# A change to a kernel

A Trainium2 kernel in raw Bass. Each change is traced through the code before it is run; then its result is given, and at the end why.

## The inputs

From the reference program:

~~~python
D_MODEL = 2048
BATCH = 1
SEQ = 256
DEPTH = 1
DEC_BATCH = 8
DEC_SEQ = 4
PAST_LEN = 2048
PAGE_SIZE = 128
HEAD_DIM = 128
N_HEADS_A = 8
N_HEADS_B = 8
N_KV_B = 2
HPG = N_HEADS_B // N_KV_B
D_A = N_HEADS_A * HEAD_DIM
D_B = N_HEADS_B * HEAD_DIM
D_KV_B = N_KV_B * HEAD_DIM
ROPE_DIM = HEAD_DIM // 4
ROPE_THETA = 500000.0
SB_QBLOCK = 128
CMP_LEN = 32
CMP_STRIDE = 16
SLC_BLOCK = 64
N_SELECT = 16
WINDOW = 512
NSA_QBLOCK = 32
WIN_QBLOCK = 128
FORCE_SCORE = 1.0e4
PEER_HEADS = 8
PEER_NKEYS = 128
PEER_N = PEER_NKEYS * PEER_NKEYS
PEER_QDIM = 256
PEER_TOPK = 16
PEER_TBLOCK = 128
ALPHA = (2 * DEPTH) ** 0.25
BETA = (8 * DEPTH) ** -0.25
LN_EPS = 1e-5
IN_SIZES = (D_A, D_A, D_A, D_B, D_KV_B, D_KV_B, D_KV_B, D_KV_B, D_KV_B, D_KV_B, 3 * N_HEADS_B)
VALUE_PARTS = (2, 5, 7, 9)
IN_COLS = 3 * D_A + D_B + 6 * D_KV_B + 3 * N_HEADS_B
kernel_name = "sb_nsa_peer_hybrid_step"
~~~

The reference program's inputs, by name, type and shape:

~~~text
x_prompt: float32 [1, 256, 2048]
x_sample: float32 [8, 4, 2048]
cache_a: float32 [1, 160, 128, 2, 8, 128]
cache_nsa: float32 [1, 160, 128, 4, 2, 128]
state_win: float32 [1, 8, 512, 2, 2, 128]
page_table: int32 [8, 16]
w_in: float32 [1, 2048, 5656]
cmp_pe_k: float32 [1, 32, 128]
cmp_w1_k: float32 [1, 32, 128, 128]
cmp_w2_k: float32 [1, 128, 128]
cmp_pe_v: float32 [1, 32, 128]
cmp_w1_v: float32 [1, 32, 128, 128]
cmp_w2_v: float32 [1, 128, 128]
w_out: float32 [1, 2048, 2048]
ln1_g: float32 [1, 2048]
ln1_b: float32 [1, 2048]
peer_w_query: float32 [1, 2048, 2048]
peer_sub_keys: float32 [1, 2, 128, 128]
peer_u: float32 [1, 16384, 2048]
peer_v: float32 [1, 16384, 2048]
ln2_g: float32 [1, 2048]
ln2_b: float32 [1, 2048]
~~~

## The kernel

This version passes the check below. Parts that the changes do not touch are left out, as marked.

~~~python
from contextlib import ExitStack, contextmanager
import numpy as np
import concourse.bass as bass
from concourse import mybir
F32 = mybir.dt.float32
U32 = mybir.dt.uint32
I32 = mybir.dt.int32
ALU = mybir.AluOpType
ACT = mybir.ActivationFunctionType
AX = mybir.AxisListType
P = 128
DM = 2048
KT = DM // P
NPROMPT = 256
NB, NT = 8, 4
NSMP = NB * NT
T = NPROMPT + NSMP
PAST, PAGE, NPAGE = 2048, 128, 16
HD = 128
NH = 8
NG, HPG = 2, 4
ROPE = 32
SEL_BLOCK, NSEL, NTOP = 64, 33, 16
WIN = 512
NCP = (NPROMPT - 32) // 16 + 1
NCS = (PAST + NT - 32) // 16 + 1
PTOK, PNEW = NPROMPT, NSMP
NGRP = T // NSMP
GROUPS_1 = 5
ROWS_1 = NSMP * (GROUPS_1 - 4)
TOK_1 = P + ROWS_1
ROWS_2 = T - TOK_1
ROWS_P = NPROMPT - TOK_1
# ... lines 34 to 39 left out
SCALE = 1.0 / float(np.sqrt(HD))
ALPHA = 2.0 ** 0.25
EPS = 1e-5
NEG = -1.0e30
# ... lines 44 to 46 left out
QA, KA, VA, QB, KC, VC, KS, VS, KW, VW = 0, 8, 16, 24, 32, 34, 36, 38, 40, 42
NM = 44
ORDER = ([QA + h for h in range(NH)] + [KC, KC + 1, VC, VC + 1] + [KA + h for h in range(NH)] + [VA + h for h in range(NH)]
         + [QB + h for h in range(NH)] + [KS, KS + 1, KW, KW + 1, VS, VS + 1, VW, VW + 1])
ROPED = [[KC, KC + 1], [QB + h for h in range(4)], [QB + h for h in range(4, NH)], [KS, KS + 1, KW, KW + 1]]
# ... lines 52 to 58 stand in the diff
_at = 0
for _name, _n in CONST_COLS.items():
    CONST_AT[_name] = _at
    _at += _n
NCONST = _at
def constants():
    c = np.zeros((P, NCONST), np.float32)
    def put(name, a):
        c[:a.shape[0], CONST_AT[name]:CONST_AT[name] + a.shape[1]] = a
# ... lines 68 to 86 left out
    rows = np.zeros((NSMP, 2, P))
# ... lines 88 to 93 left out
    put("win_add", np.where(np.arange(4)[None, :] <= row_t[:, None], NEG, 0.0))
    q = np.arange(2)[None, :, None] * P + p[:, None, None]
# ... lines 96 to 101 stand in the diff
    put("group", ((p[:, None] // 16 == p[None, :] // 16) & (p[:, None] % NT == p[None, :] % NT)).astype(np.float32))
    s = np.arange(NSEL)
# ... lines 104 to 118 left out
RING = 8
# ... lines 120 to 123 left out
SWAP_AT = {STEP[ms[-1]] + 2: n for n, ms in enumerate(ROPED)}
# ... lines 125 to 130 stand in the diff
TAPS = {taps_tick(kv, i) + piece: (kv, i, piece) for kv in range(2) for i in range(2 * NB) for piece in range(2)}
def item_ticks(after):
# ... lines 133 to 181 left out
    def __init__(self, slots):
        self.slot, self.full, self.used, self.room = {}, {}, {}, {}
        self.n, self.last, self.in_slot = 0, [-1] * slots, [0] * slots
# ... lines 185 to 192 left out
    def __init__(self):
        super().__init__(RING)
        order = []
        for step, m in enumerate(ORDER):
            order.append((("w_in", m), 1))
            for name, at in (("ak", AK_AT), ("av", AV_AT)):
                if step in at:
                    order += [((name, at[step], b4), 2) for b4 in range(4)]
        order += [(("av", i, b4), 2) for i in range(8, 16) for b4 in range(4)]
        order += [(("wo", k), 1) for k in range(16)]
        for key, dmas in order:
            self.add(key, self.n % RING, dmas)
        for k in range(16):
            self.add(("wq", k), k % 4, 1)
class Background(Items):
    def __init__(self):
        super().__init__(4)
        for i in range(4 * NB):
            self.add(("cmp", i // 16, i % 16), 2 + i % 2, 8)
        self.last[0] = self.last[1] = self.n - 1
        k = 0
        for h in range(2):
            for name, count, dmas in (("ks", 8, 8), ("kw", 2, 1), ("vs", 8, 8), ("vw", 2, 1)):
                for i in range(count):
                    self.add((name, h, i), k % 4, dmas)
                    k += 1
        self.attended = self.n
        for name in ("wo", "wq"):
            for i in range(16):
                self.add((name, i), k % 4, 1)
                k += 1
class Chain:
    def __init__(self, eng, sem):
        self.eng, self.sem, self.n, self.loop = eng, sem, 0, None
# ... lines 227 to 231 left out
    def do(self, ins):
        ins.then_inc(self.sem, 1)
        self.n += 1
        self.eng.wait_ge(self.sem, self.value())
    def tell(self, ins, sem, value):
        ins.then_inc(sem, 1)
        self.eng.wait_ge(sem, value)
# ... lines 239 to 247 left out
AT_CONST = 0
AT_SMALL = 2880
AT_H = AT_SMALL + 1344
AT_PROJ = AT_H + 3 * DM
AT_X = AT_PROJ + NM * T
AT_RING = AT_X + KT * T
AT_T = AT_RING + RING * 2048
# ... lines 255 to 257 left out
def hybrid_step(nc, dram, outs):
    stream, later_items = Stream(), Background()
    with ExitStack() as ctx:
        def sem(name):
            return ctx.enter_context(nc.semaphore(name))
        sb = ctx.enter_context(nc.sbuf_tensor("sb", [P, WORDS], F32))
        bank = [ctx.enter_context(nc.psum_tensor(f"bank{i}", [P, 512], F32)) for i in range(8)]
        def words(at, *shape):
            n = int(np.prod(shape))
            v = sb[:, at:at + n]
            if len(shape) == 1:
                return v
            names = " ".join("abcd"[:len(shape)])
            return v.rearrange(f"p ({names}) -> p {names}", **{"abcd"[i]: s for i, s in enumerate(shape)})
        const = {k: words(AT_CONST + a, CONST_COLS[k]) for k, a in CONST_AT.items()}
        ident, ones = const["ident"], const["ones"]
        _small = [AT_SMALL]
        def small(*shape):
            at = _small[0]
            _small[0] += int(np.prod(shape))
            assert _small[0] <= AT_H
# ... lines 279 to 288 stand in the diff
        soft = small(64)
# ... lines 290 to 292 left out
        ln = small(64)
        sub_keys = small(2, P)
        proj = words(AT_PROJ, NM, T)
        x_t = words(AT_X, KT, T)
# ... lines 297 to 303 stand in the diff
        x_pc, e_pc = words(AT_H, 256), words(AT_H + 256, 256)
# ... lines 305 to 344 left out
        v_b = words(AT_H + 2048, 2, 4, P)
        s_pr = [words(at, 2, 2, 2 * P) for at in (AT_H + 3072, AT_T + 6400)]
        p_pr_t = [words(at, 2, 2, 2, P) for at in (AT_H + 4096, AT_T + 7424)]
        p_prc_t = [words(AT_H + 5120 + 256 * k, 2, P) for k in range(2)]
        s_prc = [words(AT_H + 5632 + 32 * k, 2, 16) for k in range(2)]
        pr_max = [words(AT_H + 5696 + 6 * k, 6) for k in range(2)]
        pr_sum = [words(AT_H + 5708 + 6 * k, 6) for k in range(2)]
# ... lines 352 to 355 left out
        SPARSE_BANKS = (bank[2], bank[3]), (bank[6], bank[7])
        STICK_BANKS = (bank[4], bank[5]), (bank[6], bank[7]), (bank[2], bank[3]), (bank[6], bank[7])
        cmp_bank, out_bank = bank[4], bank[5]
        vp_turned, vp_in = sem("vp_turned"), sem("vp_in")
        pb_scored, pb_neg, pb_negc, pb_exp, pb_p, pb_turned, pb_turned_in, pb_cmp_in, pb_pv, pb_out = (sem(n) for n in (
            "pb_scored", "pb_neg", "pb_negc", "pb_exp", "pb_p", "pb_turned", "pb_turned_in", "pb_cmp_in", "pb_pv", "pb_out"))
# ... lines 362 to 368 stand in the diff
        o_a = words(AT_T, 2, 2, 512)
# ... lines 370 to 374 left out
        SPREAD_2 = {246 + k: (8 + k,) for k in range(8)}
# ... lines 376 to 389 stand in the diff
            at = _tail[0]
# ... lines 391 to 416 left out
        vcmp = words(AT_H + 4096, NB, NG * P)
# ... lines 418 to 438 left out
        tok_in, norm_in, sub_in = sem("tok_in"), sem("norm_in"), sem("sub_in")
        wo_evac, ln_mu, ln_sq, ln_var, ln_sd, h_in, h_turned, h_t_in = (sem(n) for n in (
            "wo_evac", "ln_mu", "ln_sq", "ln_var", "ln_sd", "h_in", "h_turned", "h_t_in"))
# ... lines 442 to 450 left out
        v_fresh_in, v_again, saved = sem("v_fresh_in"), sem("v_again"), sem("saved")
# ... lines 452 to 485 left out
        def _(sp):
# ... lines 487 to 528 left out
            def later_pages(key, first, table, chosen=range(8)):
                found = [page(sp, first + j) for j in chosen]
                rows, full = later_room(key)
                for j, pg in zip(chosen, found):
                    sp.dma_start(rows[:, 256 * j:256 * j + 256], table(pg).rearrange("a p n -> (a p) n")).then_inc(full, 16)
            def later_block(key, src):
# ... lines 535 to 540 stand in the diff
                                range(8) if kv == 0 and i < 2 else range(0, 8, 2))
                    if kv and i == 0:
                        sp.wait_ge(later_used, 16)
                        sp.dma_start(w1_one, dram["cmp_w1"][:, 1].rearrange("p (a l) e -> p a l e", a=2)).then_inc(w1_one_in, 16)
# ... lines 545 to 572 left out
        def _(act):
# ... lines 574 to 626 left out
            def values_out():
                for n in range(6):
# ... lines 629 to 636 stand in the diff
                    act.activation(s[:, n // 2, n % 2, 0:nk], s[:, n // 2, n % 2, 0:nk], ACT.Exp, bias=pr_max[u % 2][:, n:n + 1], scale=SCALE,
                                   accum_out=pr_sum[u % 2][:, n:n + 1]).then_inc(pb_exp, 1)
# ... lines 639 to 645 stand in the diff
                                   ).then_inc(pb_turned_in, 1)
            def stick_in(k):
                for j in range(2):
# ... lines 649 to 651 left out
                    act.activation(z_pr[k % 3][:, j], STICK_BANKS[k][j][:, 0:3 * P], ACT.Copy, scale=SCALE).then_inc(pa_z_in, 1)
# ... lines 653 to 672 left out
            stick_in(3)
# ... lines 674 to 682 stand in the diff
                act.activation(o_a[:, 1, c], bank[c][:, :], ACT.Copy).then_inc(o_a_in, 1)
            def norm_square(n, tt, c, junk):
                act.wait_ge(ln_mu, c)
                act.activation(junk[0:n], h_nat[0:n, tt, :], ACT.Square, bias=ln[0:n, 8 + tt:9 + tt],
                               accum_out=ln[0:n, 12 + tt:13 + tt]).then_inc(ln_sq, 1)
# ... lines 688 to 700 left out
            def exp_of_gates(tt, p):
                b = best_s[rows_of[tt], 32 * p:32 * p + 32]
                act.wait_ge(gate_arg, 4 * tt + p + 1)
                act.activation(b, b, ACT.Exp).then_inc(gate_e, 1)
            def gelu_exp16(r):
                act.wait_ge(act_arg, r + 1)
                act.activation(e16, u16, ACT.Exp, scale=-GELU_C).then_inc(act_e, 1)
            def replicate(g, q):
                if g == GROUPS_1 + 2:
# ... lines 710 to 715 stand in the diff
            def score_in(m, tt, count):
                act.wait_ge(s_mm, count)
                own = rows_of[tt]
                act.activation(s_key[tt][own, m, :], bank[5 if (m, tt) == (2, 1) else 2 + m % 2][own, P * tt:P * tt + P], ACT.Copy).then_inc(s_in, 1)
            def first_queries(m):
                act.wait_ge(wq_first, m + 1)
                act.activation(q_t[:, m % 2, 0:P], bank[(0, 5, 1)[m]][:, 0:P], ACT.Copy).then_inc(q_in, 1)
# ... lines 723 to 818 left out
            def background(t):
# ... lines 820 to 824 left out
                if t in CMP_EXP:
# ... lines 826 to 831 stand in the diff
                    pick_sums()
# ... lines 833 to 889 left out
            for t in range(SLOTS_ALL + LAG):
# ... lines 891 to 896 left out
                background(t)
                if LAG - 1 <= t < SLOTS_ALL + LAG - 1:
                    diagonal_of(t - LAG + 1)
                for item in ODD_PAGES.get(t, ()):
                    odd_rows(*item)
            act.activation(ln[:, 40:41], ones[:, 0:1], ACT.Sqrt)
            act.wait_ge(ln_mu, 7)
            act.activation(words(AT_T, 512), end_rows, ACT.Square, bias=ln[:, 34:35], accum_out=ln[:, 35:36]).then_inc(ln_sq, 1)
            act.wait_ge(ln_var, 7)
            act.activation(ln[:, 37:38], ln[:, 36:37], ACT.Sqrt).then_inc(ln_sd, 1)
# ... lines 907 to 910 left out
        def _(pe):
# ... lines 912 to 1001 left out
            def sample_values(i, j, cs=range(2)):
                half, pp = i // 8, i % 8
                if pp % 2 == 0 and j == 0:
                    pe.wait_ge(z_t_in, 4 * half + pp // 2 + 1)
                if pp == 0 and j == 0:
                    if half:
                        pe.wait_ge(proj_evac, 2 + NM)
                    else:
                        pe.wait_ge(new_dve, 3)
                rows = [arrived("av", i, b4) for b4 in range(4)]
                for c in cs:
                    for b4 in range(4):
                        r = slice(32 * b4, 32 * b4 + 32)
                        mm = pe.matmul(bank[(0 if half else 6) + c][r, :], z_t[:, half, 2 * pp + j, r],
                                       rows[b4][:, 1024 * j + 512 * c:1024 * j + 512 * c + 512],
                                       start=(pp == 0 and j == 0), stop=(pp == 7 and j == 1))
                        if j == 1 and c == 1:
                            mm.then_inc(item_used, 1)
# ... lines 1020 to 1083 left out
            for h in range(NH):
# ... lines 1085 to 1130 stand in the diff
                    pe.wait_ge(new_dve, 5)
# ... lines 1132 to 1176 left out
            sample_values(11, 1)
# ... lines 1178 to 1194 stand in the diff
                for c in range(2):
# ... lines 1196 to 1443 left out
            def out_of(i):
# ... lines 1445 to 1457 stand in the diff
                if c == 0:
                    pe.wait_ge(h_in, 6)
# ... lines 1460 to 1496 left out
            def background(t):
                if t in CMP_TURN:
                    taps_turn(*CMP_TURN[t])
                if t in TAPS:
# ... lines 1501 to 1506 stand in the diff
                    pick_group()
# ... lines 1508 to 1581 left out
        def _(dve):
# ... lines 1583 to 1595 left out
            def gate_of_tokens():
                dve.wait_ge(gate_act, 3)
                ch.do(dve.tensor_scalar_add(smp_gate_tok[0:NSMP], gates_e[0:NSMP, 48:72], 1.0))
# ... lines 1599 to 1604 stand in the diff
                    own = gate_tmp[:, h].rearrange("p (h b) -> p h b", b=3)
# ... lines 1606 to 1608 left out
            def pad_queries():
                dve.wait_ge(proj_evac, 2 + NH)
# ... lines 1611 to 1715 left out
            for n in range(2):
                dve.wait_ge(v_turned, n + 1)
                dve.tensor_copy(v_fresh[0:NSMP, 4 * n:4 * n + 4, :],
# ... lines 1719 to 1733 stand in the diff
                    src = SPARSE_BANKS[u % 2][i][:, :].rearrange("p (r k) -> p r k", r=2)[:, :, 0:nk]
# ... lines 1735 to 1757 stand in the diff
                sv = s.rearrange("p h b n -> p (h b) n")[:, :, 0:nk]
# ... lines 1759 to 1771 stand in the diff
                dve.wait_ge(pa_z_in, 2 * k + 2)
                ch.tell(dve.scalar_tensor_tensor(out=e_pr[k % 3], in0=z, scalar=-1.0, in1=z, op0=ALU.mult, op1=ALU.min), pa_neg, k + 1)
            def stick_soft(k):
                sp = sp_pr[k % 3]
# ... lines 1776 to 1812 left out
            stick_out(3)
# ... lines 1814 to 1826 stand in the diff
                    if h % 4 == 0:
                        dve.wait_ge(o_a_t, 2 * half + h // 4 + 1)
                    rows = proj[:, QA + h, PTOK + 16 * half:PTOK + 16 * half + 16].rearrange("p (b t) -> p b t", t=NT)
                    own = bank[4 + 2 * half + h // 4][:, P * (h % 4):P * (h % 4) + P].rearrange("p (b h t) -> p b h t", b=4, h=NH)[:, :, h]
                    dve.tensor_tensor(rows, rows, own, ALU.add).then_inc(mix_a, 1)
            dve.wait_ge(rows_out, 64)
            ch.do(dve.memset(q_pad, 0.0))
            for g in range(NG):
                dst = q_pad[:, :, g, 16 * g:16 * g + 16].rearrange("p b (h t) -> p b h t", t=NT)
                src = proj[:, QB + HPG * g:QB + HPG * g + HPG, PTOK:T].rearrange("p h (b t) -> p b h t", t=NT)
                ch.do(dve.tensor_copy(dst, src))
            for n, m in enumerate((KS, KW)):
# ... lines 1839 to 1846 stand in the diff
            dve.wait_ge(tok_in, 32)
# ... lines 1848 to 1864 left out
            def norm_var(n, tt, c):
                dve.wait_ge(ln_sq, c)
# ... lines 1867 to 1873 stand in the diff
                dve.wait_ge(ln_sd, c)
# ... lines 1875 to 1881 stand in the diff
# ... lines 1882 to 2090 left out
            def second_rows(n):
# ... lines 2092 to 2094 left out
                hh = h_nat[0:ROWS_2, 2, 512 * n:512 * n + 512]
# ... lines 2096 to 2101 stand in the diff
                    cmp_gelu(*CMP_GELU[s])
# ... lines 2103 to 2208 left out
            dve.wait_ge(saved, 1)
            for s in range(SLOTS_ALL):
# ... lines 2211 to 2213 left out
                    collect(COLLECT[s])
                if s >= 18 and s % 16 == 2:
                    act_finish(s // 16 - 1)
                gather_dot(s)
                if s % 16 == 15:
                    act_start(s // 16)
            act_finish(2 * NGRP - 1)
            dve.wait_ge(parts_in, 4)
            dve.wait_ge(norm_copied, 18)
            dve.wait_ge(v_used, SLOTS_ALL)
            ch.tell(dve.scalar_tensor_tensor(out=end_rows, in0=end_rows, scalar=ALPHA, in1=bank[(NGRP - 1) % 2][:, :], op0=ALU.mult, op1=ALU.add,
                                             accum_out=ln[:, 33:34]), group_out, 4 * NGRP - 3)
# ... lines 2226 to 2235 left out
        def _(pool):
# ... lines 2237 to 2249 left out
            pool.dma_start(outs["out_win_v"], dram["win_v"]).then_inc(rows_out, 16)
# ... lines 2251 to 2253 left out
            pool.dma_start(outs["out_a"], proj[:, KA:QB, :]).then_inc(rows_out, 16)
            pool.dma_start(outs["out_n"], proj[:, KC:NM, :]).then_inc(rows_out, 16)
            pool.wait_ge(o_a_t, 4)
            pool.wait_ge(mix_a, 16)
            pool.dma_start(h_nat[:, 0, :], dram["tokens"][0:P]).then_inc(tok_in, 16)
# ... lines 2259 to 2265 stand in the diff
                pool.indirect_dma_start(rows[j % 4], None, dram[table], bass.IndirectOffsetOnAxis(ap=idx, axis=0)).then_inc(full[j % 4], 16)
# ... lines 2267 to 2331 left out
    dram = {k: nc.dram_tensor("in_" + k, a.shape, _mybir.dt.from_np(a.dtype), kind="ExternalInput").ap()
            for k, a in arrays.items()}
# ... lines 2334 to 2350 left out
~~~

## The check

Each version is built for the chip and then run in the instruction-level simulator with its race detector on. The run must end, and the outputs must be finite and agree with the reference within bounds. A version can fail by a data race, a semaphore race, a deadlock, NaN or inf, wrong values, a read of memory that it has not written, or a refusal by the build. The simulator fills memory that was never written with NaN and refuses most reads of bytes that still belong to an earlier tile.

## Change 1, to the kernel above

~~~diff
--- before.py
+++ after.py
@@ -52,7 +52,7 @@
 STEP = {m: step for step, m in enumerate(ORDER)}
 VTILES = list(range(VA, VA + NH)) + [VS, VS + 1, VW, VW + 1]
 CONST_COLS = {"ident": 128, "ones": 128, "new_add": 64, "win_add": 4, "cmp_slc": 33, "group": 128, "lower": NSEL * NSEL,
-              "fold": 32, "iota16": 16,
+              "fold": 32, "iota16": 16, "strip_add": 32, "strip_cmp": 60,
               "suffix": 128, "swap": 128, "strict": 128, "causal": 256, "new_sb": 32, "cmp_add": 30, "cmp_mul": 30,
               "tok_row": 256, "head_row": 8}
 CONST_AT = {}
@@ -96,6 +96,9 @@
     seen = (np.arange(NCP)[None, None, :] * 16 + 31) <= q
     put("cmp_add", np.where(seen, 0.0, NEG).reshape(P, -1))
     put("cmp_mul", seen.astype(np.float32).reshape(P, -1))
+    put("strip_add", np.where(np.arange(32)[None, :] > p[:, None] % 32, NEG, 0.0))
+    at = P + 32 * np.arange(4)[None, :, None] + p[:, None, None] % 32
+    put("strip_cmp", np.where(np.arange(NCP)[None, None, :] * 16 + 31 <= at, 0.0, NEG).reshape(P, -1))
     i, j = np.arange(NCS)[:, None], np.arange(NSEL)[None, :]
     lo, hi = np.maximum(i * 16, j * SEL_BLOCK), np.minimum(i * 16 + 32, (j + 1) * SEL_BLOCK)
     put("cmp_slc", (np.maximum(hi - lo, 0) / 16).astype(np.float32))
@@ -125,6 +128,12 @@
 LAG = 19
 SLOTS_ALL = 32 * NGRP
 TAPS_AT = 10
+FULL_UNITS, EARLY_UNITS, UNITS = 4, 6, 12
+LATE_AT, LATE_STEP = 14, 6
+LATE = {LATE_AT + LATE_STEP * n: EARLY_UNITS + n for n in range(UNITS - EARLY_UNITS)}
+def late_ticks(after):
+    return {t + after: u for t, u in LATE.items()}
+LATE_MASK, LATE_EXP, LATE_NORM, LATE_TURN, LATE_IN, LATE_PV, LATE_OUT = (late_ticks(n) for n in (1, 2, 3, 4, 5, 6, 7))
 def taps_tick(kv, i):
     n = 2 * NB * kv + i
     return TAPS_AT + 5 * n // 2
@@ -279,10 +288,11 @@
             return words(at, *shape)
         prompt_kcmp = small(NG, 16)
         prompt_vcmp = small(NG, P)
+        cmp_pe = small(2, 32)
+        prompt_gate = small(2, 24)
         cmp_w2 = small(2, P)
-        cmp_pe = small(2, 32)
         pe_bias = small(2)
-        prompt_gate = small(2, 24)
+        strip_gate = small(4, NG, 3)
         smp_gate_tok = small(24)
         smp_gate = small(2, 3)
         gate_tmp = small(2, 24)
@@ -297,7 +307,7 @@
         ring = [words(AT_RING + 2048 * s, 2048) for s in range(RING)]
         def mix(kt):
             return proj[:, QA + kt, :] if kt < NH else proj[:, QB + kt - NH, :]
-        smp_mix_t = x_t[:, :, PTOK:T]
+        smp_mix_t = words(AT_X + 2 * DM, KT, NSMP)
         pe_prod = words(AT_H, 8, P)
         pe_quarter = words(AT_H + 1024, 4, P)
         pe_part = words(AT_H + 1536, 2, P)
@@ -362,7 +372,43 @@
         pa_z, pa_z_in, pa_neg, pa_log, pa_sp, pa_g, pa_arg, pa_exp, pa_w, pa_pv, pa_out = (sem(n) for n in (
             "pa_z", "pa_z_in", "pa_neg", "pa_log", "pa_sp", "pa_g", "pa_arg", "pa_exp", "pa_w", "pa_pv", "pa_out"))
         def prompt_unit(u):
-            return u // 4, (u // 2) % 2, 2 * (u % 2)
+            return (u // 2) % 2, 2 * (u % 2)
+        k_late = [[words(AT_PROJ + 5376 + 256 * g, 2 * P) for g in range(NG)], [words(AT_PROJ + 5888, 2 * P), words(AT_X + 2560, 2 * P)]]
+        v_late = words(AT_PROJ + 4352, 2, 4, P)
+        kcmp_late, vcmp_late = words(AT_X + 2816, NG, 16), words(AT_X + 2848, NG, P)
+        mix_2a = words(AT_CONST + CONST_AT["suffix"], NH, ROWS_P)
+        mix_2b = words(AT_CONST + CONST_AT["suffix"] + NH * ROWS_P, NG, ROWS_P // 32, HPG, 32)
+        strip_q, strip_q_in = words(AT_H + 5720, NG, HPG, 32), sem("strip_q_in")
+        def mix_2(kt, own):
+            return mix_2a[:, kt, own:own + 32] if kt < NH else mix_2b[:, (kt - NH) // HPG, own // 32, (kt - NH) % HPG, :]
+        def strip_unit(u):
+            return (u - FULL_UNITS) % 2, (u - FULL_UNITS) // 2
+        def exps_done(u):
+            return 5 * min(u, FULL_UNITS) + 3 * max(u - FULL_UNITS, 0)
+        class Strip:
+            def __init__(self, u):
+                self.g, self.j = strip_unit(u)
+                self.nk = P + 32 * (self.j + 1)
+                g, heads = self.g, slice(QB + HPG * self.g, QB + HPG * self.g + HPG)
+                if self.j == 0:
+                    k = u % 2
+                    self.q, self.out = strip_q[:, g], proj[:, heads, P:P + 32]
+                    self.k = [proj[:, KS + g, 0:self.nk], proj[:, KW + g, 0:self.nk]]
+                    self.v, self.kcmp, self.vcmp = v_b, prompt_kcmp, prompt_vcmp
+                    self.scores = SPARSE_BANKS[k][0]
+                    self.cmp, self.cmp_t, self.pv = cmp_bank[:, 0:NCP], cmp_bank[0:NCP, 0:P], out_bank[:, 0:P]
+                    self.s, self.p_t = s_pr[k][:, 0], p_pr_t[k][:, 0]
+                    self.sc, self.p_ct = s_prc[k][:, 0, 0:NCP], p_prc_t[k][0:NCP, 0]
+                    self.max, self.sum = pr_max[k], pr_sum[k]
+                else:
+                    self.q = self.out = mix_2b[:, g, self.j - 1]
+                    self.k = [k_late[n][g][:, 0:self.nk] for n in range(2)]
+                    self.v, self.kcmp, self.vcmp = v_late, kcmp_late, vcmp_late
+                    self.scores = bank[5]
+                    self.cmp, self.cmp_t, self.pv = bank[6][:, 0:NCP], bank[6][0:NCP, P:2 * P], bank[6][:, 2 * P:3 * P]
+                    self.s, self.p_t = words(AT_X, 2, 2 * P), words(AT_X + 512, 2, 2, P)
+                    self.p_ct, self.sc = words(AT_X + 1024, P)[0:NCP], words(AT_X + 1152, NCP)
+                    self.max, self.sum = words(AT_X + 1168, 6), words(AT_X + 1174, 6)
         z_t = words(AT_T, 2, NPAGE, P)
         z_nat = words(AT_T, 2, NPAGE * P)
         sp_nat, e_nat = words(AT_T + 4096, NPAGE * P), words(AT_T + 6144, NPAGE * P)
@@ -376,14 +422,13 @@
         SPREAD = {**SPREAD_1, **SPREAD_2}
         SPREAD_END = {254: 0, 255: 1}
         h_nat = words(AT_H, 3, DM)
-        h_t = x_t
-        norm = words(AT_PROJ + 2304, 2, DM)
+        h_t = words(AT_X, KT, TOK_1)
+        norm = [words(AT_PROJ + 2304, DM), words(AT_T + 6144, DM)]
         norm_2 = words(AT_PROJ + 2048, 2, DM)
         h_t2 = words(AT_PROJ + 2048, KT, ROWS_2)
-        mix_2 = words(AT_CONST + CONST_AT["suffix"], KT, ROWS_P)
         smp_norm = words(AT_PROJ, 2, DM)
         s_key = [words(AT_PROJ, 16, P), words(AT_H + DM, 16, P), words(AT_PROJ, 16, P)]
-        x_half = [words(AT_X, KT, T)[:, :, P * k:P * k + P] for k in range(2)]
+        x_half = [words(AT_X + DM * k, KT, P) for k in range(2)]
         h_rep0, h_rep1 = words(AT_H + 4096, KT, P), words(AT_PROJ + 2048, KT, P)
         _tail = [AT_PROJ + 6144]
         def tail(*shape):
@@ -535,6 +580,7 @@
                 rows, full = later_room(key)
                 sp.dma_start(rows, src).then_inc(full, 16)
             sp.wait_ge(saved, 1)
+            sp.wait_ge(h_in, 5)
             for kv in range(2):
                 for i in range(2 * NB):
                     later_pages(("cmp", kv, i), 8 * i, lambda pg: dram["nsa_t"][bass.ds(pg, 1), kv],
@@ -629,8 +675,26 @@
                     act.wait_ge(vp_turned, n + 1)
                     dst = (v_a[:, n // 2, 4 * (n % 2):4 * (n % 2) + 4] if n < 4 else v_b[:, n - 4])
                     act.activation(dst, bank[4 + n % 4][:, :].rearrange("p (a b) -> p a b", a=4), ACT.Copy).then_inc(vp_in, 1)
+            def strip_exps(u):
+                c = Strip(u)
+                act.wait_ge(pb_neg, u + 1)
+                for br in range(2):
+                    act.activation(c.s[:, br, 0:c.nk], c.scores[:, 2 * P * br:2 * P * br + c.nk], ACT.Exp, bias=c.max[:, br:br + 1], scale=SCALE,
+                                   accum_out=c.sum[:, 1 + br:2 + br]).then_inc(pb_exp, 1)
+                act.wait_ge(pb_negc, u + 1)
+                act.activation(c.sc, c.sc, ACT.Exp, scale=SCALE, accum_out=c.sum[:, 0:1]).then_inc(pb_exp, 1)
+            def strip_turned_in(u):
+                c = Strip(u)
+                for kt in range(2):
+                    rows = slice(0, P if kt == 0 else c.nk - P)
+                    act.wait_ge(pb_turned, 3 * u + kt + 1)
+                    act.activation(c.p_t[rows, kt], c.scores[rows, 2 * P * kt:2 * P * kt + 2 * P].rearrange("p (a b) -> p a b", a=2), ACT.Copy
+                                   ).then_inc(pb_turned_in, 1)
             def sparse_exps(u):
-                nk = P * (prompt_unit(u)[0] + 1)
+                if u >= FULL_UNITS:
+                    strip_exps(u)
+                    return
+                nk = P
                 s, sc = s_pr[u % 2], s_prc[u % 2]
                 act.wait_ge(pb_neg, u + 1)
                 for n in range(4):
@@ -639,7 +703,10 @@
                 act.wait_ge(pb_negc, u + 1)
                 act.activation(sc[:, :, 0:NCP], sc[:, :, 0:NCP], ACT.Exp, scale=SCALE).then_inc(pb_exp, 1)
             def sparse_turned_in(u):
-                nk = P * (prompt_unit(u)[0] + 1)
+                if u >= FULL_UNITS:
+                    strip_turned_in(u)
+                    return
+                nk = P
                 for br in range(2):
                     act.wait_ge(pb_turned, 3 * u + br + 1)
                     act.activation(p_pr_t[u % 2][:, br].rearrange("p k h n -> p (k h n)")[:, 0:2 * nk], SPARSE_BANKS[u % 2][br][:, 0:2 * nk], ACT.Copy
@@ -674,9 +741,9 @@
             stick_log(3)
             sparse_exps(0)
             stick_exp(3)
-            for u in range(8):
+            for u in range(EARLY_UNITS):
                 sparse_turned_in(u)
-                if u < 7:
+                if u < EARLY_UNITS - 1:
                     sparse_exps(u + 1)
             act.wait_ge(item_used, stream.used["av", 15, 3])
             for c in range(2):
@@ -710,6 +777,8 @@
                     act.wait_ge(later_used, later_items.n)
                 elif g >= 4:
                     act.wait_ge(rep_used, g - 1)
+                elif g == 2:
+                    act.wait_ge(pb_pv, UNITS)
                 tile, own = place(g)
                 src = h_nat[own, tile, :].rearrange("p (a b) -> p a b", a=KT)
                 act.activation(replica(g)[32 * q:32 * q + 32], src, ACT.Copy).then_inc(rep_in, 1)
@@ -826,6 +895,10 @@
                     cmp_exp_of(*CMP_EXP[t])
                 if t in CMP_OUT:
                     cmp_out(*CMP_OUT[t])
+                if t in LATE_EXP:
+                    strip_exps(LATE_EXP[t])
+                if t in LATE_IN:
+                    strip_turned_in(LATE_IN[t])
                 if t == PICK_AT + 4:
                     pick_exps()
                 elif t == PICK_AT + 10:
@@ -1085,46 +1158,89 @@
                 mm = pe.matmul(bank[3][:, NSMP * h:NSMP * h + NSMP], v_fresh[0:NSMP, h, :], z_new[0:NSMP, h, :], start=True, stop=True,
                                skip_group_check=True)
             mm.then_inc(new_pe, 1)
+            def strip_scores(u):
+                c = Strip(u)
+                for br in range(2):
+                    pe.matmul(c.scores[:, 2 * P * br:2 * P * br + c.nk], c.q.rearrange("p h t -> p (h t)"), c.k[br], start=True, stop=True, skip_group_check=True)
+                pe.matmul(c.cmp, c.q.rearrange("p h t -> p (h t)"), c.kcmp[:, c.g, 0:NCP], start=True, stop=True, skip_group_check=True).then_inc(pb_scored, 1)
+            def strip_turned(u):
+                c = Strip(u)
+                pe.wait_ge(pb_p, 2 * u + 2)
+                for kt in range(2):
+                    n = P if kt == 0 else c.nk - P
+                    for br in range(2):
+                        at = 2 * P * kt + P * br
+                        mm = pe.transpose(c.scores[0:n, at:at + P], c.s[:, br, P * kt:P * kt + n], ident)
+                    mm.then_inc(pb_turned, 1)
+            def strip_turned_cmp(u):
+                c = Strip(u)
+                pe.transpose(c.cmp_t, c.sc, ident).then_inc(pb_turned, 1)
+            def strip_values(u):
+                c = Strip(u)
+                pe.wait_ge(pb_turned_in, 2 * u + 2)
+                pe.wait_ge(pb_cmp_in, u + 1)
+                pe.wait_ge(pb_out, u)
+                for kt in range(2):
+                    n = P if kt == 0 else c.nk - P
+                    for br in range(2):
+                        pe.matmul(c.pv, c.v[0:n, kt, 2 * br + c.g, :], c.p_t[0:n, kt, br], start=(kt == 0 and br == 0), stop=False, skip_group_check=True)
+                pe.matmul(c.pv, c.vcmp[0:NCP, c.g, :], c.p_ct, start=False, stop=True, skip_group_check=True).then_inc(pb_pv, 1)
+            def late_scores(u):
+                if u == EARLY_UNITS:
+                    pe.wait_ge(saved, 1)
+                else:
+                    pe.wait_ge(pb_turned_in, 2 * u)
+                    pe.wait_ge(pb_negc, u)
+                strip_scores(u)
             def sparse_scores(u):
-                qt, g, h0 = prompt_unit(u)
-                nk = P * (qt + 1)
                 if u < 2:
                     pe.wait_ge(pa_out, (6, 8)[u])
                 else:
                     pe.wait_ge(pb_turned_in, 2 * (u - 1))
                     pe.wait_ge(pb_cmp_in, u - 1)
+                if u >= FULL_UNITS:
+                    pe.wait_ge(strip_q_in, NG)
+                    strip_scores(u)
+                    return
+                g, h0 = prompt_unit(u)
+                nk = P
                 for i in range(2):
-                    q = proj[:, QB + HPG * g + h0 + i, P * qt:P * qt + P]
+                    q = proj[:, QB + HPG * g + h0 + i, 0:P]
                     bk = SPARSE_BANKS[u % 2][i]
                     pe.matmul(bk[:, 0:nk], q, proj[:, KS + g, 0:nk], start=True, stop=True, skip_group_check=True)
                     pe.matmul(bk[:, 256:256 + nk], q, proj[:, KW + g, 0:nk], start=True, stop=True, skip_group_check=True)
                     mm = pe.matmul(cmp_bank[:, 16 * i:16 * i + NCP], q, prompt_kcmp[:, g, 0:NCP], start=True, stop=True, skip_group_check=True)
                 mm.then_inc(pb_scored, 1)
             def sparse_turned(u):
-                qt = prompt_unit(u)[0]
+                if u >= FULL_UNITS:
+                    strip_turned(u)
+                    return
                 pe.wait_ge(pb_p, 2 * u + 2)
                 for br in range(2):
-                    for kt in range(qt + 1):
-                        for i in range(2):
-                            at = P * (2 * kt + i)
-                            mm = pe.transpose(SPARSE_BANKS[u % 2][br][:, at:at + P], s_pr[u % 2][:, i, br, P * kt:P * kt + P], ident)
+                    for i in range(2):
+                        mm = pe.transpose(SPARSE_BANKS[u % 2][br][:, P * i:P * i + P], s_pr[u % 2][:, i, br, 0:P], ident)
                     mm.then_inc(pb_turned, 1)
             def sparse_turned_cmp(u):
-                if u < 7:
+                if u < EARLY_UNITS - 1:
                     pe.wait_ge(pb_negc, u + 2)
+                if u >= FULL_UNITS:
+                    strip_turned_cmp(u)
+                    return
                 for i in range(2):
                     mm = pe.transpose(cmp_bank[0:NCP, P * i:P * i + P], s_prc[u % 2][:, i, 0:NCP], ident)
                 mm.then_inc(pb_turned, 1)
             def sparse_values(u):
-                qt, g, h0 = prompt_unit(u)
+                if u >= FULL_UNITS:
+                    strip_values(u)
+                    return
+                g, h0 = prompt_unit(u)
                 pe.wait_ge(pb_turned_in, 2 * u + 2)
                 pe.wait_ge(pb_cmp_in, u + 1)
                 if u:
                     pe.wait_ge(pb_out, u)
                 out = out_bank[:, 0:2 * P]
                 for br in range(2):
-                    for kt in range(qt + 1):
-                        pe.matmul(out, v_b[:, kt, 2 * br + g, :], p_pr_t[u % 2][:, br, kt], start=(br == 0 and kt == 0), stop=False)
+                    pe.matmul(out, v_b[:, 0, 2 * br + g, :], p_pr_t[u % 2][:, br, 0], start=(br == 0), stop=False)
                 pe.matmul(out, prompt_vcmp[0:NCP, g, :], p_prc_t[u % 2][0:NCP], start=False, stop=True).then_inc(pb_pv, 1)
             def stick_scores(k):
                 if k == 2:
@@ -1178,17 +1294,16 @@
             stick_values(3)
             sample_values(12, 0)
             sparse_scores(1)
-            for u in range(8):
+            for u in range(EARLY_UNITS):
                 sparse_turned(u)
-                if u < 7:
-                    sample_values((25 + u) // 2, (25 + u) % 2, (0,))
+                sample_values((25 + u) // 2, (25 + u) % 2, (0,))
                 sparse_turned_cmp(u)
-                if u < 7:
-                    sample_values((25 + u) // 2, (25 + u) % 2, (1,))
-                if u < 6:
+                sample_values((25 + u) // 2, (25 + u) % 2, (1,))
+                if u < EARLY_UNITS - 2:
                     sparse_scores(u + 2)
                 sparse_values(u)
-            pe.wait_ge(pb_out, 8)
+            sample_values(15, 1)
+            pe.wait_ge(pb_out, EARLY_UNITS)
             pe.wait_ge(pa_out, 8)
             for half in range(2):
                 pe.wait_ge(o_a_in, 2 * half + 2)
@@ -1445,13 +1560,14 @@
                 n, kq = i // 4, i % 4
                 w = later_arrived(("wo", i)).rearrange("p (k c) -> p k c", k=4)
                 if i == 0:
+                    pe.wait_ge(pb_out, UNITS)
                     pe.wait_ge(mix_nsa, 4)
                     pe.wait_ge(turned_in, 12)
                 for kt in range(4):
                     at = 4 * kq + kt
                     first, last = kq == 0 and kt == 0, kq == 3 and kt == 3
                     for own in range(0, ROWS_2, 32):
-                        rows = mix_2[:, at, own:own + 32] if own < ROWS_P else smp_mix_t[:, at, :]
+                        rows = mix_2(at, own) if own < ROWS_P else smp_mix_t[:, at, :]
                         mm = pe.matmul(bank[2 + n][own:own + 32, :], rows, w[:, kt, :], start=first, stop=last, skip_group_check=True)
                 mm.then_inc(later_used, 1)
             def turn_second(c):
@@ -1501,6 +1617,13 @@
                     taps(*TAPS[t])
                 if t in CMP_SECOND:
                     second(*CMP_SECOND[t])
+                if t in LATE_TURN:
+                    strip_turned(LATE_TURN[t])
+                    strip_turned_cmp(LATE_TURN[t])
+                if t in LATE_PV:
+                    strip_values(LATE_PV[t])
+                if t in LATE:
+                    late_scores(LATE[t])
                 if t == PICK_AT:
                     pick_scores()
                 elif t == PICK_AT + 8:
@@ -1599,6 +1722,10 @@
                 ch.tell(dve.reciprocal(smp_gate_tok[0:NSMP], smp_gate_tok[0:NSMP]), gate_tok, 1)
                 ch.do(dve.tensor_scalar_add(gate_tmp, gates_e[:, 0:48].rearrange("p (a b) -> p a b", a=2), 1.0))
                 ch.do(dve.reciprocal(prompt_gate, gate_tmp))
+                for j in range(4):
+                    own = prompt_gate[32 * j:32 * j + 32, 1].rearrange("p (g h b) -> p g h b", g=NG, h=HPG)
+                    for h in range(HPG):
+                        ch.do(dve.tensor_copy(strip_gate[32 * h:32 * h + 32, j], own[:, :, h, :]))
             def gate_of_rows():
                 dve.wait_ge(gate_rows, 1)
                 for h in range(2):
@@ -1719,15 +1846,48 @@
                                 bank[3 - n][0:NSMP, :].rearrange("p (a b) -> p a b", a=4)).then_inc(v_fresh_in, 1)
             dve.wait_ge(new_pe, 3)
             ch.tell(dve.tensor_copy(proj[:, QA:QA + NH, PTOK:T], bank[3][:, 0:256].rearrange("p (h n) -> p h n", h=NH)), new_dve, 5)
+            for g in range(NG):
+                dve.tensor_copy(strip_q[:, g], proj[:, QB + HPG * g:QB + HPG * g + HPG, P:TOK_1]).then_inc(strip_q_in, 1)
             causal = const["causal"]
             cmp_add = const["cmp_add"].rearrange("p (q n) -> p q n", q=2)
             cmp_mul = const["cmp_mul"].rearrange("p (q n) -> p q n", q=2)
             strict = const["strict"][:, None, None, :].to_broadcast([P, 2, 2, P])
             def diagonal(t):
                 return t.rearrange("p h (a n) -> p h a n", a=3)[:, :, 0:3:2, :]
+            def strip_mask(u):
+                c = Strip(u)
+                dve.wait_ge(pb_scored, u + 1)
+                scores = c.scores.rearrange("p (r k) -> p r k", r=2)
+                diag_keys = scores[:, :, c.nk - 32:c.nk]
+                ch.do(dve.tensor_tensor(diag_keys, diag_keys, const["strip_add"][:, None, :].to_broadcast([P, 2, 32]), ALU.add))
+                ch.do(dve.tensor_reduce(c.max[:, 0:2], scores[:, :, 0:c.nk], AX.X, ALU.max))
+                ch.tell(dve.tensor_scalar(c.max[:, 0:2], c.max[:, 0:2], -SCALE, None, ALU.mult), pb_neg, u + 1)
+                ch.do(dve.tensor_tensor(c.sc, c.cmp, const["strip_cmp"][:, NCP * c.j:NCP * c.j + NCP], ALU.add))
+                ch.do(dve.tensor_reduce(c.max[:, 2:3], c.sc, AX.X, ALU.max))
+                ch.tell(dve.tensor_scalar(c.sc, c.sc, c.max[:, 2:3], None, ALU.subtract), pb_negc, u + 1)
+            def strip_norm(u):
+                c = Strip(u)
+                dve.wait_ge(pb_exp, exps_done(u + 1))
+                f = c.sum[:, 0:3]
+                ch.do(dve.tensor_scalar_max(f, f, 1e-30))
+                ch.do(dve.reciprocal(f, f))
+                ch.do(dve.tensor_tensor(f, f, strip_gate[:, c.j, c.g, :], ALU.mult))
+                s = c.s[:, :, 0:c.nk]
+                ch.tell(dve.tensor_tensor(s, s, c.sum[:, 1:3, None].to_broadcast([P, 2, c.nk]), ALU.mult), pb_p, 2 * u + 1)
+                ch.tell(dve.tensor_scalar(c.sc, c.sc, c.sum[:, 0:1], None, ALU.mult), pb_p, 2 * u + 2)
+            def strip_cmp_in(u):
+                c = Strip(u)
+                dve.wait_ge(pb_turned, 3 * u + 3)
+                dve.tensor_copy(c.p_ct, c.cmp_t).then_inc(pb_cmp_in, 1)
+            def strip_out(u):
+                c = Strip(u)
+                dve.wait_ge(pb_pv, u + 1)
+                ch.tell(dve.tensor_copy(c.out, c.pv.rearrange("p (a b) -> p a b", a=HPG)), pb_out, u + 1)
             def sparse_mask(u):
-                qt, g, h0 = prompt_unit(u)
-                nk = P * (qt + 1)
+                if u >= FULL_UNITS:
+                    strip_mask(u)
+                    return
+                nk = P
                 s, mx = s_pr[u % 2], pr_max[u % 2]
                 dve.wait_ge(pb_scored, u + 1)
                 for i in range(2):
@@ -1735,23 +1895,26 @@
                     ch.do(dve.tensor_tensor(s[:, i, :, 0:nk], src, causal[:, None, 2 * P - nk:].to_broadcast([P, 2, nk]), ALU.add))
                 src = cmp_bank[:, 0:32].rearrange("p (h n) -> p h n", n=16)[:, :, 0:NCP]
                 sc = s_prc[u % 2][:, :, 0:NCP]
-                ch.do(dve.tensor_tensor(sc, src, cmp_add[:, qt, None, :].to_broadcast([P, 2, NCP]), ALU.add))
+                ch.do(dve.tensor_tensor(sc, src, cmp_add[:, 0, None, :].to_broadcast([P, 2, NCP]), ALU.add))
                 ch.do(dve.tensor_reduce(mx[:, 0:4].rearrange("p (a b) -> p a b", a=2), s[:, :, :, 0:nk], AX.X, ALU.max))
                 ch.tell(dve.tensor_scalar(mx[:, 0:4], mx[:, 0:4], -SCALE, None, ALU.mult), pb_neg, u + 1)
                 ch.do(dve.tensor_reduce(mx[:, 4:6], sc, AX.X, ALU.max))
                 ch.tell(dve.tensor_tensor(sc, sc, mx[:, 4:6, None].to_broadcast([P, 2, NCP]), ALU.subtract), pb_negc, u + 1)
             def sparse_norm(u):
-                qt, g, h0 = prompt_unit(u)
-                nk = P * (qt + 1)
+                if u >= FULL_UNITS:
+                    strip_norm(u)
+                    return
+                g, h0 = prompt_unit(u)
+                nk = P
                 s, sums = s_pr[u % 2], pr_sum[u % 2]
                 sc = s_prc[u % 2][:, :, 0:NCP]
                 dve.wait_ge(pb_exp, 5 * u + 5)
-                ch.do(dve.tensor_tensor(sc, sc, cmp_mul[:, qt, None, :].to_broadcast([P, 2, NCP]), ALU.mult))
+                ch.do(dve.tensor_tensor(sc, sc, cmp_mul[:, 0, None, :].to_broadcast([P, 2, NCP]), ALU.mult))
                 ch.do(dve.tensor_reduce(sums[:, 4:6], sc, AX.X, ALU.add))
                 ch.do(dve.tensor_scalar_max(sums, sums, 1e-30))
                 ch.do(dve.reciprocal(sums, sums))
                 at = 3 * (HPG * g + h0)
-                gate = prompt_gate[:, qt, at:at + 6].rearrange("p (h b) -> p h b", b=3)
+                gate = prompt_gate[:, 0, at:at + 6].rearrange("p (h b) -> p h b", b=3)
                 f = sums[:, 0:4].rearrange("p (h b) -> p h b", b=2)
                 ch.do(dve.tensor_tensor(f, f, gate[:, :, 1:3], ALU.mult))
                 ch.do(dve.tensor_tensor(sums[:, 4:6], sums[:, 4:6], gate[:, :, 0], ALU.mult))
@@ -1759,13 +1922,19 @@
                 ch.tell(dve.tensor_tensor(sv, sv, sums[:, 0:4, None].to_broadcast([P, 4, nk]), ALU.mult), pb_p, 2 * u + 1)
                 ch.tell(dve.tensor_tensor(sc, sc, sums[:, 4:6, None].to_broadcast([P, 2, NCP]), ALU.mult), pb_p, 2 * u + 2)
             def sparse_cmp_in(u):
+                if u >= FULL_UNITS:
+                    strip_cmp_in(u)
+                    return
                 dve.wait_ge(pb_turned, 3 * u + 3)
                 dve.tensor_copy(p_prc_t[u % 2][0:NCP], cmp_bank[0:NCP, 0:256].rearrange("p (a b) -> p a b", a=2)).then_inc(pb_cmp_in, 1)
             def sparse_out(u):
-                qt, g, h0 = prompt_unit(u)
+                if u >= FULL_UNITS:
+                    strip_out(u)
+                    return
+                g, h0 = prompt_unit(u)
                 dve.wait_ge(pb_pv, u + 1)
                 at = QB + HPG * g + h0
-                ch.tell(dve.tensor_copy(proj[:, at:at + 2, P * qt:P * qt + P], out_bank[:, 0:2 * P].rearrange("p (a b) -> p a b", a=2)),
+                ch.tell(dve.tensor_copy(proj[:, at:at + 2, 0:P], out_bank[:, 0:2 * P].rearrange("p (a b) -> p a b", a=2)),
                         pb_out, u + 1)
             def stick_neg(k):
                 z = z_pr[k % 3]
@@ -1814,13 +1983,13 @@
             sparse_mask(1)
             sparse_cmp_in(0)
             sparse_norm(1)
-            for u in range(8):
-                if u < 6:
+            for u in range(EARLY_UNITS):
+                if u < EARLY_UNITS - 2:
                     sparse_mask(u + 2)
                 sparse_out(u)
-                if u < 7:
+                if u < EARLY_UNITS - 1:
                     sparse_cmp_in(u + 1)
-                if u < 6:
+                if u < EARLY_UNITS - 2:
                     sparse_norm(u + 2)
             for half in range(2):
                 for h in range(NH):
@@ -1839,8 +2008,16 @@
                 ch.do(dve.tensor_copy(k_new[:, n], proj[:, m:m + NG, PTOK:T]))
             dve.wait_ge(mix_a, 16)
             ch.do(dve.tensor_copy(smp_mix_t[:, 0:NH, :], proj[:, QA:QA + NH, PTOK:T]))
-            for k, m in enumerate((QA, QB)):
-                ch.do(dve.tensor_copy(mix_2[:, NH * k:NH * k + NH, :], proj[:, m:m + NH, TOK_1:NPROMPT]))
+            ch.do(dve.tensor_copy(kcmp_late, prompt_kcmp))
+            ch.do(dve.tensor_copy(vcmp_late[0:NCP], prompt_vcmp[0:NCP]))
+            for n, m in enumerate((KS, KW)):
+                for g in range(NG):
+                    ch.do(dve.tensor_copy(k_late[n][g], proj[:, m + g, 0:NPROMPT]))
+            ch.do(dve.tensor_copy(v_late, v_b))
+            ch.do(dve.tensor_copy(mix_2a, proj[:, QA:QA + NH, TOK_1:NPROMPT]))
+            for g in range(NG):
+                late = proj[:, QB + HPG * g:QB + HPG * g + HPG, TOK_1:NPROMPT].rearrange("p h (j t) -> p j h t", t=32)
+                ch.do(dve.tensor_copy(mix_2b[:, g], late))
             dve.wait_ge(v_again, 1)
             ch.do(dve.memset(v_new, 0.0))
             ch.tell(dve.tensor_copy(v_new[0:NSMP], bank[2][0:NSMP, :].rearrange("p (a b) -> p a b", a=4)), saved, 1)
@@ -1867,7 +2044,7 @@
                 v = ln[0:n, 12 + tt:13 + tt]
                 ch.tell(dve.tensor_scalar(v, v, 1.0 / DM, EPS, ALU.mult, ALU.add), ln_var, c)
             def norm_gain(n, tt, gain, part):
-                ch.do(dve.scalar_tensor_tensor(out=part[0:n], in0=h_nat[0:n, tt, :], scalar=ln[0:n, 8 + tt:9 + tt], in1=gain[0:n, 0, :],
+                ch.do(dve.scalar_tensor_tensor(out=part[0:n], in0=h_nat[0:n, tt, :], scalar=ln[0:n, 8 + tt:9 + tt], in1=gain[0][0:n],
                                                op0=ALU.add, op1=ALU.mult))
             def norm_offset(n, tt, gain, part, c, done, count, pieces):
                 sd = ln[0:n, 16 + tt:17 + tt]
@@ -1875,7 +2052,7 @@
                 ch.do(dve.reciprocal(sd, sd))
                 for k in range(pieces):
                     at = slice(DM // pieces * k, DM // pieces * (k + 1))
-                    ch.tell(dve.scalar_tensor_tensor(out=h_nat[0:n, tt, at], in0=part[0:n, at], scalar=sd, in1=gain[0:n, 1, at],
+                    ch.tell(dve.scalar_tensor_tensor(out=h_nat[0:n, tt, at], in0=part[0:n, at], scalar=sd, in1=gain[1][0:n, at],
                                                      op0=ALU.mult, op1=ALU.add), done, count + k)
             def norm_scale(n, tt, gain, c, done, count):
                 x, sd, mu = h_nat[0:n, tt, :], ln[0:n, 16 + tt:17 + tt], ln[0:n, 8 + tt:9 + tt]
@@ -2096,6 +2273,14 @@
                 ch.tell(dve.scalar_tensor_tensor(out=hh, in0=hh, scalar=ALPHA, in1=bank[2 + n][0:ROWS_2, :], op0=ALU.mult, op1=ALU.add,
                                                  accum_out=ln[0:ROWS_2, 28 + n:29 + n]), wo_evac, 8 + n + 1)
             def background(s):
+                if s in LATE_OUT:
+                    strip_out(LATE_OUT[s])
+                if s in LATE_MASK:
+                    strip_mask(LATE_MASK[s])
+                if s in LATE_NORM:
+                    strip_norm(LATE_NORM[s])
+                if s in LATE_IN:
+                    strip_cmp_in(LATE_IN[s])
                 if s in CMP_SUM:
                     cmp_sums(*CMP_SUM[s])
                 if s in CMP_GELU:
@@ -2259,7 +2444,7 @@
             pool.dma_start(h_nat[0:ROWS_1, 1, :], dram["tokens"][P:TOK_1]).then_inc(tok_in, 16)
             pool.wait_ge(rows_out, 64)
             for i in range(2):
-                pool.dma_start(norm[:, i, :], dram["norms"][i:i + 1, :].to_broadcast([P, DM])).then_inc(norm_in, 16)
+                pool.dma_start(norm[i], dram["norms"][i:i + 1, :].to_broadcast([P, DM])).then_inc(norm_in, 16)
             pool.wait_ge(chosen, 1)
             pool.wait_ge(item_used, stream.used["wo", 15])
             def gather(table, rows, idx, full, j):
~~~

### Trace

1. The diff, hunk by hunk.
- Constants: `strip_add` (32) and `strip_cmp` (60) go in before `suffix`.
- Unit counts: `FULL_UNITS`, `EARLY_UNITS`, `UNITS` = 4, 6, 12, with `LATE` ticks 14, 20, ..., 44.
- `small`: `cmp_pe` and `prompt_gate` move up, and `strip_gate` is added.
- `smp_mix_t`, `h_t` and `x_half` get new layouts in AT_X.
- New buffers: `k_late`, `v_late`, `kcmp_late`, `vcmp_late`, `mix_2a`, `mix_2b`, `strip_q`, and the class `Strip` (banks 2/6 and 4, 5 early; 5, 6 late).
- `norm` becomes two separate pieces.
- SP: `later_pages` work waits for `h_in` 5.
- ACT: `strip_exps`, `strip_turned_in`, a `pb_pv` wait at g == 2, late ticks.
- PE: strip scores, turns and values; the early loop is cut to 6; `out_of` waits for `pb_out` 12.
- DVE: `strip_gate` and `strip_q` copies, strip functions, copies into the late buffers before `saved`, late ticks.
- Pool: the norm loads follow the new list.

2. Constants space. Up to `iota16` the columns sum to 128+128+64+4+33+128+1089+32+16 = 1622; the new ones bring `suffix` to 1714, and the total is 2710, below AT_SMALL = 2880. `mix_2a` and `mix_2b` take 768 + 768 words from 1714, so they end at 3250, which is 370 words into `small`. Those words hold `prompt_kcmp` (32), `prompt_vcmp` (256), `cmp_pe` (64), and 18 words of `prompt_gate`. Are they still needed? `kcmp_late` and `vcmp_late` are copied ahead of `mix_2a` on the same engine, and `strip_gate` is taken earlier from `prompt_gate`. `cmp_w2` starts at word 400, past 370. The uses of `cmp_pe` are left out. Nothing printed breaks here.

3. Strip geometry. Units 4..11 give g = 0, 1 and j = 0..3, so nk = 160, 192, 224, 256. Row p is head p//32, token p%32, matching `c.q.rearrange("p h t -> p (h t)")`. The diagonal block is columns nk-32..nk, and `strip_add` masks column > p%32; the query sits at 128+32j+p%32. `strip_cmp` uses the same position. Sum columns are cmp, slc, win, and `strip_gate[:, c.j, c.g, :]` has that order. The count `exps_done(u+1)` is 20 + 3 per strip: 23 at u = 4, 26 at u = 5, 44 at u = 11; `strip_exps` increments twice and then once. The arithmetic agrees.

4. Turn counters. `strip_turned` increments `pb_turned` once per kt and `strip_turned_cmp` once: three per unit, as in full units. `pb_turned_in` has two per unit. The `2 * u + 2` and `3 * u + 3` thresholds fit.

5. Bank use during the turn. For a strip both key tiles go to one bank: `at = 2 * P * kt + P * br` in `c.scores`, with an increment after kt = 0 (columns 0..255). ACT waits `3 * u + kt + 1` and reads columns 0..255 while PE goes straight on to kt = 1, columns 256..511 of the same bank. Does any line keep them apart? PE has no wait between the two kt trips. The Trainium skill's page "PSUM — Partial Sum Buffer" says two engines on one bank and quadrant collide even at disjoint columns. For u = 4, kt = 1 writes partitions 0..31, and ACT reads 0..127, so quadrant 0 is shared. This stays open as an unordered bank access.

6. Late PE order. At tick 20 PE runs `strip_values(6)`, then `late_scores(7)`. The first ends in bank 6 columns 256..383 with `pb_pv` 7; the second writes bank 6 columns 0..14. DVE `strip_out(6)` waits only for `pb_pv` 7 and reads bank 6. `late_scores(7)` waits for `pb_turned_in` 14 and `pb_negc` 7, neither of which follows `strip_out(6)`. The same kind of overlap recurs.

7. AT_X. `h_t` is 16·160 = 2560 words, `k_late` 2560..2816, `kcmp_late` to 2848, `vcmp_late` to 3104, `smp_mix_t` 4096..4608: disjoint. Late scratch at 0..1180 lies inside `h_t` and `x_half[0]`, and `x_half[1]` covers 2048..4096. ACT's `pe`-side guard is `act.wait_ge(pb_pv, UNITS)` at g == 2; `pb_pv` 12 follows the last PE read of `k_late`, `vcmp_late` and the scratch. Which replica each g takes and at what tick is left out, so neither the cover nor a possible stall can be settled.

8. AT_PROJ. `norm[0]` ends at 4352, `v_late` 4352..5376, `k_late` 5376..6144, `tail` from 6144. These words belong to KA and VA, which `out_a` stores from; DVE passed `dve.wait_ge(rows_out, 64)` before writing them. QB starts at 24·288 = 6912, and is not touched by the late buffers.

9. Sources of the late copies. `ch.do(dve.tensor_copy(v_late, v_b))` reads `v_b = words(AT_H + 2048, 2, 4, P)`: AT_H+2048..3071, all 128 partitions. Who else writes those words? `h_nat = words(AT_H, 3, DM)`, so tile 1 is AT_H+2048..4095. Pool does `pool.wait_ge(o_a_t, 4)`, `pool.wait_ge(mix_a, 16)`, loads `h_nat[:, 0, :]`, then on the next line `pool.dma_start(h_nat[0:ROWS_1, 1, :], dram["tokens"][P:TOK_1])`, with ROWS_1 = 32. That writes partitions 0..31 of the same words.

10. Is the copy ordered before that DMA? `mix_a` reaches 16 at the last of DVE's 16 `tensor_tensor(...).then_inc(mix_a, 1)`. After them DVE waits `rows_out` 64, clears and refills `q_pad`, copies `k_new`, `smp_mix_t`, `kcmp_late`, `vcmp_late`, four `k_late` pieces, and only then reads `v_b`. Pool is released by the very increment that precedes all this, and its printed lines contain no wait on `saved` or anything after the copy ahead of that DMA. In the other direction, DVE's `dve.wait_ge(tok_in, 32)` is below the copy. So read and write are ordered in neither direction.

11. Was this hazard present earlier? Previously `v_b` was last read by PE in `sparse_values(7)`, and DVE's `sparse_out(7)` waited on `pb_pv` before any `mix_a`, so Pool's load came after the last read. The new copy moves the last read of `v_b` past the release. If the load lands first, partitions 0..31 of `v_late` hold token rows, and late units would also produce wrong values; but the unordered pair exists on every schedule.

12. Remaining places. `norm[1]` at AT_T+6144..8191 covers the odd `s_pr` and `p_pr_t`; Pool is past `mix_a` 16, which follows `sparse_out(5)`, the last early unit. `strip_q` ends at AT_H+5976, inside 6144, and PE waits `strip_q_in` 2 before reading it; other early owners of those words are left out. The SP wait on `h_in` 5 lets DVE and Pool proceed independently. No cycle is visible among the printed waits.

13. Weighing. The `v_b` copy against the `h_nat` tile 1 load is a true overlap in partitions 0..31 and 1024 words, with no ordering on any schedule, and is met before the loop. The bank overlaps of steps 5 and 6 are of the same class. Wrong values would only be a consequence. The forecast is a data race.

Verdict before the run: it fails with a data race (chance of passing: 5 in 100).

### Result

The version failed with a data race.

~~~text
PsumBankConflict: PSUM bank conflict (core 0): Activation READ(bank2) and the earlier PE WRITE(bank2) both use PSUM bank 2, partitions 0-31, and nothing orders them: the earlier instruction is PE instruction #1762 and engine Activation is only synchronized with PE instructions through #1760.
Prior Instruction I-15458 :  PE Matmult out=[dt.float32@bank2_set+384:[[512, 32], [1, 128]]] in=[dt.float32@sb_set:[[53200, 128], [1, 128]], dt.float32@sb_set+7680:[[53200, 128], [1, 32]]] start_tensor_calc=True stop_tensor_calc=True is_transpose=True tile_size=(128, 32) tile_position=(0, 0)  update:S[pb_turned]++1
Current Instruction I-8277 : ACT Activation wait:S[pb_turned]>=13 out=[dt.float32@sb_set+8320:[[53200, 128], [1, 256]]] in=[dt.float32@bank2_set:[[512, 128], [1, 256]], 0, 1, 0] func=ActivationFunctionType.Copy  update:S[pb_turned_in]++1
~~~

## Trying a fix

Step 5 found it: ACT's `pb_turned` >= 13 is unit 4's kt = 0 count; PE #1762, bank 2 column 384, is a kt = 1 transpose. ACT must wait for both tiles, late units included. The unordered pairs of steps 6 and 9-10 need `pb_out` and a release after the `v_b` copy.

~~~diff
--- before.py
+++ after.py
@@ -688,5 +688,5 @@
                 for kt in range(2):
                     rows = slice(0, P if kt == 0 else c.nk - P)
-                    act.wait_ge(pb_turned, 3 * u + kt + 1)
+                    act.wait_ge(pb_turned, 3 * u + 2)
                     act.activation(c.p_t[rows, kt], c.scores[rows, 2 * P * kt:2 * P * kt + 2 * P].rearrange("p (a b) -> p a b", a=2), ACT.Copy
                                    ).then_inc(pb_turned_in, 1)
@@ -1192,4 +1192,5 @@
                     pe.wait_ge(pb_turned_in, 2 * u)
                     pe.wait_ge(pb_negc, u)
+                    pe.wait_ge(pb_out, u)
                 strip_scores(u)
             def sparse_scores(u):
@@ -2014,5 +2015,5 @@
                 for g in range(NG):
                     ch.do(dve.tensor_copy(k_late[n][g], proj[:, m + g, 0:NPROMPT]))
-            ch.do(dve.tensor_copy(v_late, v_b))
+            ch.tell(dve.tensor_copy(v_late, v_b), mix_a, 17)
             ch.do(dve.tensor_copy(mix_2a, proj[:, QA:QA + NH, TOK_1:NPROMPT]))
             for g in range(NG):
@@ -2440,5 +2441,5 @@
             pool.dma_start(outs["out_n"], proj[:, KC:NM, :]).then_inc(rows_out, 16)
             pool.wait_ge(o_a_t, 4)
-            pool.wait_ge(mix_a, 16)
+            pool.wait_ge(mix_a, 17)
             pool.dma_start(h_nat[:, 0, :], dram["tokens"][0:P]).then_inc(tok_in, 16)
             pool.dma_start(h_nat[0:ROWS_1, 1, :], dram["tokens"][P:TOK_1]).then_inc(tok_in, 16)
~~~

Count 3u + 2 follows both key tiles, and PE rewrites that bank only after `pb_turned_in`. `pb_out` orders each late bank 6 read before the next scores; the seventeenth `mix_a` orders the `v_b` copy before Pool's load. The main risk is that PE at tick 20 now waits for DVE's slot 21, a deadlock if slot 20 needs later PE work. Left-out users of banks 5 and 6 and the late scratch may hide another race, so passing is about even. Chance of passing: 50 in 100.

The patched version passed the check.

The run confirms that the reported pair is ordered and that no wait deadlocks; the patched version was not run on a chip. The patch cures the fault. No run tested the `pb_out` and `mix_a` hunks alone. ACT's first copy no longer overlaps the kt = 1 transposes. Waiting at 17 above both token loads also holds tile 0's, which needs no such wait; between the loads it would do. The `pb_negc` wait in `late_scores` is redundant with or without the patch: PE has already waited in `strip_turned` for the previous unit's `pb_p`, which DVE raises after that `pb_negc`.

## Why change 1 failed

The rule that decides the case is that two engines on one PSUM bank and quadrant need an order even at disjoint columns; it is the Trainium skill's, from its PSUM page. Before the change `sparse_turned` gave each `pb_turned` increment a bank of its own, `SPARSE_BANKS[u % 2][br]`, so ACT read one bank while PE filled the other. On a chip, if the accesses coincide, the page gives `PSUM_COLLISION`, and colliding reads mostly get wrong data.

The trace in hindsight. Step 5 found the reported pair, down to the shared quadrant, but left it "open"; step 13 led with the `v_b` copy instead, although unit 4 runs before that copy. So the forecast of a data race came true, but on another pair than the one it rested on first.

The `v_b` race of steps 9 to 11 follows from printed lines, and the patched version orders it by the seventeenth `mix_a`. Step 6's bank 6 overlap is ordered there too, by `pe.wait_ge(pb_out, u)`. The message names neither, so no run showed them.

Step 12 is false in "covers the odd `s_pr` and `p_pr_t`": odd `p_pr_t` runs AT_T+7424..8447, and `norm[1]` ends at AT_T+8191. Steps 2, 7 and 12 met left-out lines and said so.

To carry over. When a change packs several PE results that are signalled one by one into a single PSUM bank, check that another engine's read of the first is ordered against every later write into a quadrant it shares, even where the columns are disjoint: either the read waits for the write, or the write waits for the read.
